# A change to a kernel

A Trainium2 kernel in Tile. Each change is traced through the code before it is run; then its result is given, and at the end why.

## The inputs

From the reference program:

~~~python
D_MODEL = 1024
BATCH = 1
SEQ = 256
DEPTH = 2
MLSTM_HEADS = 4
MLSTM_HEAD_DIM = D_MODEL // MLSTM_HEADS
MLSTM_WIDTH = MLSTM_HEADS * MLSTM_HEAD_DIM
MLSTM_CHUNK = 64
QK_CONV_WIDTH = 4
CONV_WIDTH = D_MODEL
SHORT_CONV_K = 3
D_FF = 3584
N_EXPERTS = 8
TOP_K = 2
N_DENSE = (DEPTH + 1) // 2
N_MOE = DEPTH // 2
ALPHA = (2 * DEPTH) ** 0.25
BETA = (8 * DEPTH) ** -0.25
LN_EPS = 1e-5
SPLIT_SIZES = (2 * MLSTM_WIDTH, MLSTM_WIDTH, MLSTM_WIDTH, MLSTM_HEADS, MLSTM_HEADS,
               CONV_WIDTH, CONV_WIDTH, CONV_WIDTH, D_MODEL, D_MODEL)
PROJ_WIDTH = sum(SPLIT_SIZES)
kernel_name = 'hybrid_mlstm_shortconv_moe_deepnorm'
_drawn_inputs = setup_inputs
def setup_inputs(seed: int = 0) -> dict:
    key = jax.random.key(seed)
    ks = jax.random.split(key, 20)
    f32 = jnp.float32
    nrm = lambda k, shape, scale: jax.random.normal(k, shape, f32) * scale
    D, H, W, Wc = D_MODEL, MLSTM_HEADS, MLSTM_WIDTH, CONV_WIDTH
    b_gates = jnp.concatenate(
        [nrm(ks[5], (DEPTH, H), 0.1),
         jnp.linspace(3.0, 6.0, H, dtype=f32)[None, :] + nrm(ks[6], (DEPTH, H), 0.1)], axis=-1)
    return {
        'x': nrm(ks[0], (BATCH, SEQ, D), 1.0),
        'c': nrm(ks[1], (BATCH, D), 1.0),
        'w_ada': nrm(ks[2], (DEPTH, D, 6 * D), 0.5 * D ** -0.5),
        'b_ada': nrm(ks[3], (DEPTH, 6 * D), 0.02),
        'w_in': nrm(ks[4], (DEPTH, D, PROJ_WIDTH), D ** -0.5),
        'b_gates': b_gates,
        'conv_qk': nrm(ks[7], (DEPTH, QK_CONV_WIDTH, 2 * W), QK_CONV_WIDTH ** -0.5),
        'hn_gain': 1.0 + nrm(ks[8], (DEPTH, W), 0.05),
        'conv_short': nrm(ks[9], (DEPTH, SHORT_CONV_K, Wc), SHORT_CONV_K ** -0.5),
        'w_out': nrm(ks[10], (DEPTH, D, D), BETA * D ** -0.5),
        'ln_g': 1.0 + nrm(ks[11], (DEPTH, 2, D), 0.05),
        'ln_b': nrm(ks[12], (DEPTH, 2, D), 0.02),
        'dense_w13': nrm(ks[13], (N_DENSE, D, 2 * D_FF), D ** -0.5),
        'dense_w2': nrm(ks[14], (N_DENSE, D_FF, D), BETA * D_FF ** -0.5),
        'w_router': nrm(ks[15], (N_MOE, D, N_EXPERTS), D ** -0.5),
        'moe_w13': nrm(ks[16], (N_MOE, N_EXPERTS, D, 2 * D_FF), D ** -0.5),
        'moe_w2': nrm(ks[17], (N_MOE, N_EXPERTS, D_FF, D), BETA * D_FF ** -0.5),
    }
def setup_inputs(seed=0):
    import zlib
    import numpy as np
    out = dict(_drawn_inputs(seed))
    spreads = {}
    factors = {'hn_gain': 3.098}
    for name, (base, spread) in spreads.items():
        noise = np.random.default_rng([zlib.crc32(name.encode()), seed]).standard_normal(out[name].shape)
        drawn = base * np.exp(spread * noise) if base else spread * noise
        out[name] = __import__('jax').numpy.asarray(drawn.astype(out[name].dtype))
    for name, factor in factors.items():
        out[name] = (out[name] * factor).astype(out[name].dtype)
    return out
~~~

## The kernel

This version passes the check below. Parts that the changes do not touch are left out, as marked.

~~~python
# ... lines 1 to 3 stand in the diff
from concourse import mybir
from concourse._compat import with_exitstack
from concourse.masks import make_identity
F32 = mybir.dt.float32
F32R = mybir.dt.float32r
BF = mybir.dt.bfloat16
I32 = mybir.dt.int32
AF = mybir.ActivationFunctionType
OP = mybir.AluOpType
AX = mybir.AxisListType
D = 1024
S = 256
H = 4
DH = 256
FF = 3584
NE = 8
KC = D // 128
STEPS = FF // 512
ALPHA = 4.0 ** 0.25
EPS = 1e-5
# ... lines 24 to 29 stand in the diff
SH_A, SC_A, G_A, SH_F, SC_F, G_F = range(6)
@with_exitstack
def trunk(ctx: ExitStack, tc: tile.TileContext, x, c, w_ada, b_ada, w_in, b_gates, conv_qk,
          hn_gain, conv_short, w_out, ln_g, ln_b, dense_w13, dense_w2, w_router, moe_w13,
          moe_w2, out):
    nc = tc.nc
    V, A, T, G = nc.vector, nc.scalar, nc.tensor, nc.gpsimd
    const = ctx.enter_context(tc.tile_pool(name="const", bufs=1))
    wts = ctx.enter_context(tc.tile_pool(name="wts", bufs=1))
    big = ctx.enter_context(tc.tile_pool(name="big", bufs=6))
    half = ctx.enter_context(tc.tile_pool(name="half", bufs=5))
    rows = ctx.enter_context(tc.tile_pool(name="rows", bufs=1))
    small = ctx.enter_context(tc.tile_pool(name="small", bufs=2))
    before_moe = ctx.enter_context(ExitStack())
    dense = before_moe.enter_context(tc.tile_pool(name="dense", bufs=1))
    psum = ctx.enter_context(tc.tile_pool(name="psum", bufs=8, space=bass.MemoryType.PSUM))
    def bank(shape=(128, 512), name="bank"):
        return psum.tile(list(shape), F32, tag="bank", name=name)
# ... lines 48 to 52 left out
        return half.tile(list(shape), dt, tag="h4", name=name)
    def bcast(src, n):
        return bass.AP(tensor=src.tensor, offset=src.offset, ap=[[0, 128], [1, n]])
    def split(hi, lo, src):
        A.copy(hi, src)
        V.tensor_tensor(lo, src, hi.bitcast(F32), op=OP.subtract)
# ... lines 59 to 65 left out
    def load(src):
        raw = turn("raw", NRAW, F32, 2048).rearrange("p (a b) -> p a b", a=src.shape[1])
        nc.sync.dma_start(raw, src)
        return raw
    def convert(raw):
        a = raw.shape[1]
        hi = turn("hi", NHI, F32R, 1024).rearrange("p (a b) -> p a b", a=a)
# ... lines 73 to 84 stand in the diff
    make_identity(nc, ident)
    ones = const.tile([128, 128], F32, name="ones")
    V.memset(ones, 1.0)
    neghalf = const.tile([128, 1], F32, name="neghalf")
    V.memset(neghalf, -0.5)
    cT = const.tile([128, 8], F32, name="cT")
    nc.scalar.dma_start(cT, c[0].rearrange("(p j) -> p j", j=8))
    cond = const.tile([128, 8], F32, name="cond")
    A.activation(cond, cT, AF.Silu)
# ... lines 94 to 100 stand in the diff
        T.transpose(pt[:, 0:n], r, ident[0:n, 0:n])
        A.copy(t, pt[:, 0:n])
    badaT = const.tile([128, 96], F32, name="badaT")
    rows_to_cols(badaT, 96, [(slice(0, 96), b_ada.rearrange("l (s p) -> (l s) p", p=128))])
    prm = [const.tile([128, 128], F32, name=f"prm{l}") for l in range(2)]
    bg = const.tile([64, 2], F32, name="bg")
    def params():
        V.memset(bg, 0.0)
        for l in range(2):
            rows_to_cols(prm[l], 128, [
                (slice(0, 64), conv_qk[l].rearrange("t (c p) -> (t c) p", p=128)),
                (slice(64, 88), conv_short[l].rearrange("t (c p) -> (t c) p", p=128)),
                (slice(88, 96), hn_gain[l].rearrange("(c p) -> c p", p=128)),
# ... lines 114 to 120 left out
    def ada_acc(l, s, hf, accs=None):
        c0 = s * D + hf * 512
        acc = accs or [dense.tile([128, 512], F32, tag=f"acc{i}", bufs=2 - i, name=f"acc{i}") for i in range(2)]
        for jh in range(2):
            raw = load(wada[l][:, jh * 4:jh * 4 + 4, c0:c0 + 512])
# ... lines 126 to 135 left out
    def ada_col(l, s, dst, plus, hf, accs=None):
        acc = ada_acc(l, s, hf, accs)
        def then():
            pt = bank((128, 4, 128))
# ... lines 140 to 146 left out
    def ada_row(l, s, dst, hf):
        c0 = s * D + hf * 512
# ... lines 149 to 151 left out
        def then():
            pt = bank()
# ... lines 154 to 165 left out
    def col_tasks(l, s, plus):
        dst = small.tile([128, 8], F32, tag="adac", bufs=4, name="adac")
        tasks.extend([lambda hf=hf: ada_col(l, s, dst, plus, hf) for hf in range(2)])
        return dst
    def row_tasks(l, s):
        dst = (rows if s == G_F else dense).tile([128, D], F32, tag="g1", name="g1")
        tasks.extend([lambda hf=hf: ada_row(l, s, dst, hf) for hf in range(2)])
# ... lines 173 to 175 left out
        V.tensor_scalar(t, var, EPS, None, op0=OP.add)
        G.tensor_tensor(dst, t, neghalf, op=OP.pow)
# ... lines 178 to 188 left out
        for hf in range(2):
# ... lines 190 to 196 left out
    def ln_rows(l, i, scale=None):
# ... lines 198 to 201 left out
        if scale is not None:
            A.mul(g, g, scale)
            A.mul(b, b, scale)
        return g, b
    def residual(z, g, b):
        xA = tok8("xA")
        for tb in range(2):
            G.tensor_tensor(xA[:, tb], z[:, tb], g, op=OP.mult)
            G.tensor_tensor(xA[:, tb], xA[:, tb], b, op=OP.add)
        return xA
    def fold(l, i, sc1, sh):
        g, b = lng_col(l, i)
        Gc = small.tile([128, 8], F32, tag="Gc", name="Gc")
        Bc = small.tile([128, 8], F32, tag="Bc", name="Bc")
        V.tensor_tensor(Gc, g, sc1, op=OP.mult)
# ... lines 217 to 242 stand in the diff
                for kk in range(2):
                    k = kh * 4 + k2 * 2 + kk
                    first = k == 0 and f % 2 == 0
# ... lines 246 to 255 stand in the diff
        T.matmul(o, alo, whi, start=False, stop=False)
        T.matmul(o, ahi, wlo, start=False, stop=stop)
    def proj_units(y, parts, k0, ahi, alo, start, stop):
        for tb in range(2):
            ts = slice(tb * 128, tb * 128 + 128)
            for hf in range(2):
                hs = slice(hf * 512, hf * 512 + 512)
                for i, (whi, wlo) in enumerate(parts):
                    k = k0 + i
                    passes(y[tb][hf], ahi[:, k, ts], alo[:, k, ts], whi[:, 0, hs], wlo[:, 0, hs],
                           start and i == 0, stop and i == len(parts) - 1)
    def gates(mix, l, win, hi, lo):
        gst_hi = turn("hi", NHI, F32R, 1024).rearrange("p (k m) -> p k m", m=128)
        gst_lo = turn("lo", NHI, F32R, 1024).rearrange("p (k m) -> p k m", m=128)
        G.memset(gst_hi.bitcast(F32), 0.0)
        G.memset(gst_lo.bitcast(F32), 0.0)
        grow = mix.tile([36, S], F32, name="grow")
        G.memset(grow, 0.0)
        gr = mix.tile([128, KC, 8], F32, name="graw")
        nc.scalar.dma_start(gr, win[:, :, C_IG:C_IG + 8])
        for src, dst in ((slice(4, 8), slice(0, 4)), (slice(0, 4), slice(32, 36))):
            A.copy(gst_hi[:, :, dst], gr[:, :, src])
            V.tensor_tensor(gst_lo[:, :, dst], gr[:, :, src], gst_hi[:, :, dst].bitcast(F32), op=OP.subtract)
        pg = bank()
        for k in range(KC):
# ... lines 281 to 287 stand in the diff
        A.activation(e, e, AF.Exp)
        A.activation(e, e, AF.Ln, bias=1.0)
        V.scalar_tensor_tensor(f, f, 0.0, e, op0=OP.min, op1=OP.subtract)
        V.tensor_tensor_scan(bb, ones[0:4, 0:1].to_broadcast([4, S]), f, 0.0, op0=OP.mult, op1=OP.add)
        V.tensor_tensor(r, r, bb, op=OP.subtract)
        V.tensor_tensor_scan(M, r, r, 0.0, op0=OP.max, op1=OP.max)
        V.tensor_tensor(e, bb, M, op=OP.add)
        V.tensor_copy(grow[0:4], r)
        A.activation(grow[32:36], e, AF.Exp, scale=-1.0)
        gcol = mix.tile([128, 2, 36], F32, name="gcol")
        def then():
            pc = bank((128, 2, 36))
# ... lines 300 to 303 left out
    def qk_conv(mix, cpads, l, gi, banks, dst):
        for b in range(2):
            cp = cpads[(gi * 2 + b) % 2]
            A.copy(cp[:, :, 3:3 + S], banks[b])
            for m in range(2):
                ch = gi * 4 + b * 2 + m
# ... lines 310 to 321 left out
        A.activation(W, W, AF.Exp, scale=-1.0)
# ... lines 323 to 335 left out
        for tb in range(2):
# ... lines 337 to 359 left out
    def head_out(h, hms, hmT):
        pt = bank((128, 2, S))
        for tb in range(2):
            for c in range(2):
                T.transpose(pt[:, c, tb * 128:tb * 128 + 128], hms[tb][:, c * 128:c * 128 + 128], ident)
        A.copy(hmT[:, 2 * h:2 * h + 2, :], pt)
    @with_exitstack
    def mixer(ctx, l, z, norms, Gc, Bc, xA, g1):
        mix = ctx.enter_context(tc.tile_pool(name=f"mix{l}", bufs=1))
        cpads = [mix.tile([128, 2, S + 3], F32, name=f"cpad{i}") for i in range(2)]
        upads = [mix.tile([128, 2, S + 2], F32, name=f"upad{i}") for i in range(1)]
        for t in cpads:
            G.memset(t[:, :, 0:3], 0.0)
        for t in upads:
            G.memset(t[:, :, 0:2], 0.0)
        v_ext = mix.tile([128, 2, H, DH + 1], F32, name="v_ext")
# ... lines 376 to 383 stand in the diff
        def v_out(pv, cg, tb):
            A.copy(v_ext[:, tb, 2 * cg:2 * cg + 2, 0:DH], pv)
        qk0 = None
        if norms is None:
            qk0 = group_banks()
# ... lines 389 to 402 stand in the diff
            xA = xA(z)
# ... lines 404 to 410 stand in the diff
                        make_h(tb, z, Gc, Bc, hi, lo)
                    pv = bank((128, 2, DH))
                    for k in range(KC):
                        v_passes(pv, tb, k, *parts[k // 2])
                    v_out(pv, cg, tb)
                if cg == 0:
                    xA = xA(z)
                background()
# ... lines 419 to 428 stand in the diff
        def attend(i):
            if i >= 2 and i - 2 < H:
                head_out(i - 2, hms.pop(i - 2), hmT)
            if i >= 1 and i - 1 < H:
                hms[i - 1] = head_num(mix, v_ext, i - 1, Ps.pop(i - 1), gcol)
            if i < H:
# ... lines 435 to 448 stand in the diff
                V.tensor_tensor(up[:, :, 2:2 + S], b[i], cc[:, 2 * i:2 * i + 2], op=OP.mult)
                for m in range(2):
                    ch = 64 + h2 * 4 + i * 2 + m
                    w = [prm[l][:, ch + t * 8:ch + t * 8 + 1] for t in range(3)]
                    V.tensor_scalar(cv[:, i * 2 + m], up[:, m, 0:S], w[0], None, op0=OP.mult)
                    for t in range(1, 3):
# ... lines 455 to 476 stand in the diff
            for i in range(2):
                A.activation(sa[:, 2 * i:2 * i + 2], b[i], AF.Sigmoid)
                for m in range(2):
                    ch = i * 2 + m
                    gc = 88 + h2 * 4 + ch
                    V.scalar_tensor_tensor(so[:, ch], so[:, ch], prm[l][:, gc:gc + 1], sa[:, ch],
                                           op0=OP.mult, op1=OP.mult)
                cs = slice(h2 * 4 + i * 2, h2 * 4 + i * 2 + 2)
                ls = slice(i * 2, i * 2 + 2)
                V.tensor_tensor(so[:, ls], so[:, ls], hmT[:, cs], op=OP.mult)
                V.tensor_tensor(so[:, ls], so[:, ls], cv[:, ls], op=OP.add)
# ... lines 488 to 504 stand in the diff
        def down(j, ghi, glo):
            if j == 0:
# ... lines 507 to 522 stand in the diff
                        make_h(tb, z, Gc, Bc, hi, lo)
                    ts = slice(tb * 128, tb * 128 + 128)
                    pa = bank()
                    for k in range(KC):
                        whi, wlo = parts[k // 2]
                        passes(pa, hi[:, k, ts], lo[:, k, ts], whi[:, k % 2], wlo[:, k % 2], k == 0, k == KC - 1)
                    if c0 == 0:
                        A.activation(s[:, tb], pa, AF.Silu)
                    else:
                        V.tensor_tensor(s[:, tb], pa, s[:, tb], op=OP.mult)
            ghi, glo = h4("g_hi", F32R), h4("g_lo", F32R)
            def then():
                for q in range(2):
                    pt = bank((128, 2, S))
                    for cc in range(2):
                        for tb in range(2):
                            f0 = (2 * q + cc) * 128
                            T.transpose(pt[:, cc, tb * 128:tb * 128 + 128], s[:, tb, f0:f0 + 128], ident)
                    split(ghi[:, 2 * q:2 * q + 2], glo[:, 2 * q:2 * q + 2], pt)
            second.append(then)
            return ghi, glo
# ... lines 544 to 555 stand in the diff
                V.tensor_tensor(s[:, ls], b[i], s[:, ls], op=OP.mult)
                split(ghi[:, ls], glo[:, ls], s[:, ls])
            background()
            down(*prev)
            prev = (j, ghi, glo)
        background_all()
        down(*prev)
        gb = ln_rows(l, 1, ALPHA)
        return [lambda z, tb=tb: norm(tb, y[tb], xA, g1, z) for tb in range(2)], gb
    def moe_input(norms, Gc, Bc):
        z, hf = tok8("z"), t8("hf")
        for tb in range(2):
            norms[tb](z)
            for q in range(2):
                pt = bank((128, 4, 128))
                for cc in range(4):
                    ch = q * 4 + cc
                    T.transpose(pt[:, cc], z[:, tb, ch * 128:ch * 128 + 128], ident)
# ... lines 574 to 583 stand in the diff
        const = ctx.enter_context(tc.tile_pool(name="mconst", bufs=1))
        small = ctx.enter_context(tc.tile_pool(name="msmall", bufs=2))
        xgs = ctx.enter_context(tc.tile_pool(name="xgs", bufs=1))
        wr = const.tile([128, KC, NE], F32, name="wr")
        nc.scalar.dma_start(wr, kview(w_router[0]))
        iota8 = const.tile([128, 2, NE], F32, name="iota8")
        G.iota(iota8, pattern=[[0, 2], [1, NE]], base=0, channel_multiplier=0, allow_small_or_imprecise_dtypes=True)
# ... lines 591 to 596 left out
        before = const.tile([128, 128], BF, name="before")
        V.memset(before, 1.0)
        G.affine_select(before, before, pattern=[[1, 128]], compare_op=OP.is_gt, fill=0.0, base=0,
                        channel_multiplier=-1)
        ones_b = const.tile([128, 128], BF, name="ones_b")
        V.memset(ones_b, 1.0)
        zhi, zlo = tok8("z_hi", F32R), tok8("z_lo", F32R)
        for tb in range(2):
# ... lines 605 to 610 left out
        pt = bank((128, 2, NE))
        for tb in range(2):
# ... lines 613 to 627 left out
        V.tensor_tensor(mask, oh[0], oh[1], op=OP.add)
        pp = bank((128, 3, NE))
        for o, parts in ((2, ((ones_b, 0), (ones_b, 1))), (0, ((before, 0),)), (1, ((ones_b, 0), (before, 1)))):
# ... lines 631 to 634 left out
        V.tensor_tensor(e2, m[1], m[0], op=OP.subtract)
        A.activation(e2, e2, AF.Exp)
        V.tensor_scalar(p[1], e2, 1.0, None, op0=OP.add)
        V.reciprocal(p[0], p[1])
        V.tensor_tensor(p[1], e2, p[0], op=OP.mult)
# ... lines 640 to 642 left out
        V.tensor_tensor(gate, oh[0], oh[1], op=OP.add)
# ... lines 644 to 650 left out
        def order():
# ... lines 652 to 668 left out
            cs = const.tile([128, NR], F32, name="cs")
# ... lines 670 to 686 left out
                             lo_pool.tile([128, 2 * D], F32R, tag=tag, name="x_lo"))
            return sets[odd]
        def gather(blocks, odd):
            n = len(blocks)
            Dm = small.tile([128, 2, n, 128], F32R, tag="Dm", bufs=1, name="Dm")
            for tb in range(2):
# ... lines 693 to 716 stand in the diff
            pt = bank()
            for tb in range(2):
                t = small.tile([128, 128], F32, tag="Gt", name="Gt")
                V.tensor_scalar(t, slot, pc[:, tb], gc[:, tb], op0=OP.is_equal, op1=OP.mult)
                T.transpose(pt[:, tb * 128:tb * 128 + 128], t, ident)
            gs = small.tile([128, 1], F32, tag="gs", bufs=4, name="gs")
            V.tensor_reduce(gs, pt[:, 0:S], axis=AX.X, op=OP.add)
            DT = small.tile([128, S], F32R, tag="DT", bufs=3, name="DT")
            V.tensor_scalar(DT, pt[:, 0:S], 0.0, None, op0=OP.is_gt)
            return gs, DT
        def block_passes(o, hi, lo, whi, wlo, start, stop):
            if lo is None:
                T.matmul(o, hi, whi, start=start, stop=False)
# ... lines 730 to 744 stand in the diff
                                block_passes(pa[i], hi[:, k], None if lo is None else lo[:, k], whi[:, kk],
                                             wlo[:, kk], k == 0, k == KC - 1)
                for i, (hi, lo, bl) in enumerate(xs):
                    src, dst = pa[i], s[i]
                    if lo is None:
                        t = small.tile([128, 512], F32, tag="ms", bufs=3, name="mt")[0:64]
                        A.copy(t, src[64:128])
                        V.tensor_tensor(t, src[0:64], t, op=OP.add)
                        src, dst = t, dst[0:64]
                    if c0 < FF:
                        A.activation(dst, src, AF.Silu)
                    else:
                        V.tensor_tensor(dst, src, dst, op=OP.mult)
            return s
        def turned(xs, s):
            out_ = []
            for i, (hi, lo, bl) in enumerate(xs):
                n = 64 if lo is None else 128
                pt = bank((128, 4, n))
                for cc in range(4):
                    T.transpose(pt[:, cc], s[i][0:n, cc * 128:cc * 128 + 128], ident[0:n, 0:n])
                ghi = small.tile([128, 4, 128], F32R, tag="mg_hi", bufs=3, name="mg_hi")
                if lo is None:
                    split(ghi[:, :, 0:64], ghi[:, :, 64:128], pt)
                    out_.append((ghi, None))
                else:
                    glo = small.tile([128, 4, 128], F32R, tag="mg_lo", bufs=2, name="mg_lo")
# ... lines 772 to 781 stand in the diff
                            hs = slice(hf_ * 512, hf_ * 512 + 512)
                            block_passes(y[hf_], ghi[:, cc], None if glo is None else glo[:, cc], whi[:, 0, hs],
                                         wlo[:, 0, hs], j == 0 and cc == 0, j == STEPS - 1 and cc == 3)
        def combine(y, gs, DT):
            yhi = h4("y_hi", F32R, (128, 2, 512))
            ylo = h4("y_lo", F32R, (128, 2, 512))
            for hf_ in range(2):
                t = small.tile([128, 512], F32, tag="ms", bufs=3, name="yf")
                V.scalar_tensor_tensor(t, y[hf_], gs, g1[:, hf_ * 512:hf_ * 512 + 512], op0=OP.mult, op1=OP.mult)
                split(yhi[:, hf_], ylo[:, hf_], t)
            def then():
                for tb in range(2):
                    for hf_ in range(2):
                        po = bank()
                        ts = slice(tb * 128, tb * 128 + 128)
                        T.matmul(po, DT[:, ts], yhi[:, hf_], start=True, stop=False)
                        T.matmul(po, DT[:, ts], ylo[:, hf_], start=False, stop=True)
                        a = acc[:, tb, hf_ * 512:hf_ * 512 + 512]
                        V.tensor_tensor(a, po, a, op=OP.add)
            return then
        def col(t, e):
            return t[:, :, e:e + 1]
        def dyn(w, e):
            return w[0][bass.ds(e, 1)].rearrange("o (c p) n -> p (o c) n", p=128)
# ... lines 806 to 822 stand in the diff
                gs_ = turned(xs, s)
                if j == 0:
# ... lines 825 to 831 stand in the diff
        regs = [nc.values_load(ints[0:1, r:r + 1], engines=[mybir.EngineType.SP], min_val=0, max_val=last)
                for r in range(NR)]
        w13_r, w2_r = [dyn(moe_w13, r) for r in regs], [dyn(moe_w2, r) for r in regs]
# ... lines 835 to 851 stand in the diff
            def pair(r):
                if r < NR:
                    nxt[:] = gather([(col(pos_r, i), col(gate_r, i), slots[0], False) for i in (r, r + 1)],
                                    (r + 1) // 2 + 1)
# ... lines 856 to 863 stand in the diff
            ctr = const.tile([128, 1], F32, name="ctr")
            V.memset(ctr, 0.0)
            V.memset(gate0[:, :, last:NE], 0.0)
            with tc.For_i(0, NE, 1) as e:
                one = small.tile([128, 2, NE], F32, tag="one", name="one")
                V.tensor_scalar(one, iota8, ctr, None, op0=OP.is_equal)
                pg = small.tile([128, 3, 2, 1], F32, tag="pg", name="pg")
                for i, src in enumerate((pos, gate0, gate)):
                    t = small.tile([128, 2, NE], F32, tag="one2", name="one2")
                    V.tensor_tensor(t, one, src, op=OP.mult)
                    V.tensor_reduce(pg[:, i], t, axis=AX.X, op=OP.add)
                V.tensor_scalar(ctr, ctr, 1.0, None, op0=OP.add)
# ... lines 876 to 886 stand in the diff
        for tb in range(2):
            r = acc[:, tb].rearrange("p (a b) -> p a b", a=2)
            st = small.tile([128, 2, 6], F32, tag="fst", name="fst")
            for hf_ in range(2):
                stats(st, r, hf_)
            mv, rstd = mean_rstd(st)
            nm = small.tile([128, 1], F32, tag="nm", name="nm")
            V.scalar_tensor_tensor(nm, mv[:, 0:1], -1.0, rstd, op0=OP.mult, op1=OP.mult)
            for hf_ in range(2):
                hs = slice(hf_ * 512, hf_ * 512 + 512)
                o = acc[:, tb, hs]
                A.activation(o, o, AF.Identity, bias=nm, scale=rstd)
# ... lines 899 to 904 stand in the diff
        for s, dst, plus in ((SH_A, sh0, 0.0), (SC_A, sc0, 1.0)):
            a = h4("accs", F32, (128, 2, 512))
            parts.append(ada_col(0, s, dst, plus, hf, [a[:, 0], a[:, 1]]))
        for then in parts:
            then()
    def first_residual(z):
        xA = tok8("xA")
        V.tensor_scalar(xA, z, ALPHA, None, op0=OP.mult)
        return xA
    norms = None
    for l in range(2):
        if l == 0:
            Gc, Bc, res = sc0, sh0, first_residual
        else:
            z = tok8("z")
            Gc, Bc = fold(0, 1, sc1, sh)
            res = lambda z, gb=gb: residual(z, *gb)
        g1 = row_tasks(l, G_A)
        sh, sc1 = col_tasks(l, SH_F, 0.0), col_tasks(l, SC_F, 1.0)
        if l == 1:
            g1f = row_tasks(l, G_F)
        norms, gb = mixer(l, z, norms, Gc, Bc, res, g1)
        Gc, Bc = fold(l, 0, sc1, sh)
# ... lines 928 to 934 stand in the diff
            moe(z, hf, gb, Gc, Bc, l, g1f)
_INS = ['x', 'c', 'w_ada', 'b_ada', 'w_in', 'b_gates', 'conv_qk', 'hn_gain', 'conv_short', 'w_out', 'ln_g',
        'ln_b', 'dense_w13', 'dense_w2', 'w_router', 'moe_w13', 'moe_w2']
_OUTS = [((1, 256, 1024), 'float32')]
def kernel(**inputs):
    import numpy as _np
    import concourse.bacc as _bacc
    import concourse.tile as _tile
    from concourse import mybir as _mybir
    from concourse.bass_utils import run_bass_kernel_spmd as _run
    nc = _bacc.Bacc("TRN2", target_bir_lowering=False, num_devices=1)
    arrays, args = {}, []
    for name in _INS:
        a = _np.ascontiguousarray(inputs[name])
        arrays[f"in_{name}_dram"] = a
        args.append(nc.dram_tensor(f"in_{name}_dram", a.shape, _mybir.dt.from_np(a.dtype), kind="ExternalInput").ap())
    for i, (shape, dtype) in enumerate(_OUTS):
        dt = _mybir.dt.from_np(_np.dtype(dtype))
        args.append(nc.dram_tensor(f"out_{i}_dram", shape, dt, kind="ExternalOutput").ap())
# ... lines 954 to 956 left out
    got = tuple(r.results[0][f"out_{i}_dram"] for i in range(len(_OUTS)))
    return got[0]
~~~

## The check

Each version is built for the chip and then run in the instruction-level simulator with its race detector on. The run must end, and the outputs must be finite and agree with the reference within bounds. A version can fail by a data race, a semaphore race, a deadlock, NaN or inf, wrong values, a read of memory that it has not written, or a refusal by the build. The simulator fills memory that was never written with NaN and refuses most reads of bytes that still belong to an earlier tile. Tile gives a tile its slot at its first write; tiles of one tag take their slots in the order in which the code first writes them, while other ready work may be reordered; a deadlock over slots is found when the kernel is built.

## Change 1, to the kernel above

~~~diff
--- before.py
+++ after.py
@@ -1,3 +1,4 @@
+from collections import deque
 from contextlib import ExitStack
 import concourse.bass as bass
 import concourse.tile as tile
@@ -24,6 +25,7 @@
 OFF = 1000.0
 NRAW = 5
 NHI = 6
+AHEAD = 3
 NR = NE - 1
 C_QK, C_V, C_O, C_IG, C_FG = 0, 2048, 3072, 4096, 4100
 C_CB, C_CC, C_CX, C_GA, C_GB = 4104, 5128, 6152, 7176, 8200
@@ -73,12 +75,28 @@
         lo = turn("lo", NHI, F32R, 1024).rearrange("p (a b) -> p a b", a=a)
         split(hi, lo, raw)
         return hi, lo
-    def converts(raw):
+    def halves(raw):
         n = raw.shape[1] // 2
-        for i in range(2):
-            yield convert(raw[:, i * n:i * n + n])
-    def unit(src):
-        return converts(load(src))
+        return [raw[:, i * n:i * n + n] for i in range(2)]
+    plan, loaded, made = deque(), deque(), deque()
+    def load_ahead(n):
+        while len(loaded) < n and plan:
+            loaded.extend(halves(load(plan.popleft())))
+    def convert_ahead(n):
+        while len(made) < n and (loaded or plan):
+            load_ahead(1)
+            made.append(convert(loaded.popleft()))
+    def unit(ahead=AHEAD):
+        for _ in range(2):
+            convert_ahead(1)
+            yield made.popleft()
+            convert_ahead(ahead)
+    def two_units():
+        return [hl for _ in range(2) for hl in unit(NHI - 4)]
+    def cols(w, c0):
+        return [w[:, kh * 4:kh * 4 + 4, c0:c0 + 512] for kh in range(2)]
+    def rows_of(w, k0, n=2):
+        return [w[:, k0 + 2 * u:k0 + 2 * u + 2, :] for u in range(n)]
     def kview(w):
         return w.rearrange("(c p) n -> p c n", p=128)
     ident = const.tile([128, 128], F32, name="ident")
@@ -94,7 +112,7 @@
     z = tok8("z_in")
     nc.scalar.dma_start(z, x[0].rearrange("(t p) d -> p t d", p=128))
     def rows_to_cols(t, n, srcs):
-        r = small.tile([128, 256], F32, tag="hf", bufs=3, name="prow")[0:n, 0:128]
+        r = small.tile([128, 512], F32, tag="hf", bufs=2, name="prow")[0:n, 0:128]
         for d, src in srcs:
             nc.scalar.dma_start(r[d], src)
         pt = bank()
@@ -217,26 +235,30 @@
         V.tensor_tensor(Bc, b, sc1, op=OP.mult)
         V.tensor_tensor(Bc, Bc, sh, op=OP.add)
         return Gc, Bc
-    def affine_parts(hi, lo, src, g, b):
-        n = src.shape[-1]
-        A.activation(hi, src, AF.Identity, bias=b, scale=g)
-        t = small.tile([128, 256], F32, tag="hf", bufs=3, name="hf")
-        V.tensor_scalar(t[:, 0:n], src, g, b, op0=OP.mult, op1=OP.add)
-        V.tensor_tensor(lo, t[:, 0:n], hi.bitcast(F32), op=OP.subtract)
+    def affine_tile(n, m):
+        return small.tile([128, 512], F32, tag="hf", bufs=2, name="hf").rearrange("p (a b) -> p a b", a=n)[:, :, 0:m]
+    def affine(dst, src, g, b, on_act):
+        if on_act:
+            A.activation(dst, src, AF.Identity, bias=b, scale=g)
+        else:
+            V.tensor_scalar(dst, src, g, b, op0=OP.mult, op1=OP.add)
     def make_h(tb, z, Gc, Bc, hi, lo, qs=(0, 1)):
         s = slice(tb * 128, tb * 128 + 128)
         for q in qs:
             pt = bank((128, 4, 128))
+            t = affine_tile(4, 128)
             for cc in range(4):
                 ch = q * 4 + cc
                 T.transpose(pt[:, cc], z[:, tb, ch * 128:ch * 128 + 128], ident)
             for cc in range(4):
                 ch = q * 4 + cc
-                affine_parts(hi[:, ch, s], lo[:, ch, s], pt[:, cc], Gc[:, ch:ch + 1], Bc[:, ch:ch + 1])
+                affine(t[:, cc], pt[:, cc], Gc[:, ch:ch + 1], Bc[:, ch:ch + 1], (tb if len(qs) == 1 else q) == 0)
+            cs = slice(q * 4, q * 4 + 4)
+            split(hi[:, cs, s], lo[:, cs, s], t)
     def group_banks():
         return [bank((128, 2, S), name="grp") for _ in range(2)]
-    def group_half(out_, w, c0, hi, lo, kh):
-        for k2, (whi, wlo) in enumerate(unit(w[:, kh * 4:kh * 4 + 4, c0:c0 + 512])):
+    def group_half(out_, hi, lo, kh):
+        for k2, (whi, wlo) in enumerate(unit()):
             for f in range(4):
                 o = out_[f // 2][:, f % 2, :]
                 fs = slice(f * 128, f * 128 + 128)
@@ -246,10 +268,10 @@
                     T.matmul(o, whi[:, kk, fs], hi[:, k], start=first, stop=False, skip_group_check=True)
                     T.matmul(o, whi[:, kk, fs], lo[:, k], start=False, stop=False, skip_group_check=True)
                     T.matmul(o, wlo[:, kk, fs], hi[:, k], start=False, stop=k == KC - 1, skip_group_check=True)
-    def group(w, c0, hi, lo):
+    def group(hi, lo):
         out_ = group_banks()
         for kh in range(2):
-            group_half(out_, w, c0, hi, lo, kh)
+            group_half(out_, hi, lo, kh)
         return out_
     def passes(o, ahi, alo, whi, wlo, start, stop):
         T.matmul(o, ahi, whi, start=start, stop=False)
@@ -281,7 +303,8 @@
             T.matmul(pg[:, 0:S], gst_hi[:, k], hi[:, k], start=k == 0, stop=False)
             T.matmul(pg[:, 0:S], gst_hi[:, k], lo[:, k], start=False, stop=False)
             T.matmul(pg[:, 0:S], gst_lo[:, k], hi[:, k], start=False, stop=k == KC - 1)
-        f, e, bb, r, M = (mix.tile([4, S], F32, name=n) for n in ("gf", "ge", "gb", "gr", "gM"))
+        f, e, bb, r = (mix.tile([4, S], F32, name=n) for n in ("gf", "ge", "gb", "gr"))
+        M = f
         V.tensor_scalar(f, pg[0:4, 0:S], bg[0:4, l:l + 1], None, op0=OP.add)
         A.activation(r, pg[32:36, 0:S], AF.Identity, bias=bg[32:36, l:l + 1])
         V.scalar_tensor_tensor(e, f, -1.0, f, op0=OP.mult, op1=OP.min)
@@ -376,8 +399,6 @@
         G.memset(v_ext[:, :, :, DH:DH + 1], 1.0)
         win = kview(w_in[l])
         hi, lo = t8("h_hi", F32R), t8("h_lo", F32R)
-        def v_unit(cg, kh):
-            return unit(win[:, kh * 4:kh * 4 + 4, C_V + cg * 512:C_V + cg * 512 + 512])
         def v_passes(pv, tb, k, whi, wlo):
             ts = slice(tb * 128, tb * 128 + 128)
             passes(pv, hi[:, k, ts], lo[:, k, ts], whi[:, k % 2], wlo[:, k % 2], k == 0, k == KC - 1)
@@ -389,14 +410,15 @@
             pvs = [[bank((128, 2, DH)) for _ in range(2)] for _ in range(2)]
             for kh in range(2):
                 cond_half(kh)
+                expect_start(kh)
                 for tb in range(2):
                     make_h(tb, z, Gc, Bc, hi, lo, (kh,))
                 for cg in range(2):
-                    for k2, hl in enumerate(v_unit(cg, kh)):
+                    for k2, hl in enumerate(unit()):
                         for tb in range(2):
                             for kk in range(2):
                                 v_passes(pvs[cg][tb], tb, kh * 4 + k2 * 2 + kk, *hl)
-                group_half(qk0, win, C_QK, hi, lo, kh)
+                group_half(qk0, hi, lo, kh)
             for cg in range(2):
                 for tb in range(2):
                     v_out(pvs[cg][tb], cg, tb)
@@ -404,7 +426,7 @@
             params()
         else:
             for cg in range(2):
-                parts = [hl for kh in range(2) for hl in v_unit(cg, kh)]
+                parts = two_units()
                 for tb in range(2):
                     if cg == 0:
                         norms[tb](z)
@@ -419,10 +441,10 @@
         M, gcol, gates_then = gates(mix, l, win, hi, lo)
         q, k = t8("q"), t8("k")
         for gi in range(4):
-            b = qk0 if gi == 0 and qk0 else group(win, C_QK + gi * 512, hi, lo)
+            b = qk0 if gi == 0 and qk0 else group(hi, lo)
             qk_conv(mix, cpads, l, gi, b, (q, k)[gi // 2])
             background(False)
-            if gi == 0:
+            if gi == 1:
                 gates_then()
         hmT = t8("hmT")
         Ps, hms = {}, {}
@@ -435,14 +457,13 @@
                 Ps[i] = head_scores(mix, i, q, k, M, gcol)
             background()
         for h2 in range(2):
-            o = h2 * 512
             i0 = 6 * h2
-            b = group(win, C_CC + o, hi, lo)
+            b = group(hi, lo)
             cc = h4("cc")
             for i in range(2):
                 A.copy(cc[:, 2 * i:2 * i + 2], b[i])
             attend(i0)
-            b = group(win, C_CX + o, hi, lo)
+            b = group(hi, lo)
             cv = h4("cv")
             for i in range(2):
                 up = upads[0]
@@ -455,22 +476,22 @@
                         V.scalar_tensor_tensor(cv[:, i * 2 + m], up[:, m, t:t + S], w[t], cv[:, i * 2 + m],
                                                op0=OP.mult, op1=OP.add)
             attend(i0 + 1)
-            b = group(win, C_CB + o, hi, lo)
+            b = group(hi, lo)
             for i in range(2):
                 V.tensor_tensor(cv[:, 2 * i:2 * i + 2], b[i], cv[:, 2 * i:2 * i + 2], op=OP.mult)
             attend(i0 + 2)
-            b = group(win, C_GB + o, hi, lo)
+            b = group(hi, lo)
             sg = h4("sg")
             for i in range(2):
                 A.activation(sg[:, 2 * i:2 * i + 2], b[i], AF.Sigmoid)
             V.tensor_tensor(cv, cv, sg, op=OP.mult)
             attend(i0 + 3)
-            b = group(win, C_O + o, hi, lo)
+            b = group(hi, lo)
             so = h4("so")
             for i in range(2):
                 A.activation(so[:, 2 * i:2 * i + 2], b[i], AF.Sigmoid)
             attend(i0 + 4)
-            b = group(win, C_GA + o, hi, lo)
+            b = group(hi, lo)
             if h2 == 0:
                 mhi, mlo = t8("m_hi", F32R), t8("m_lo", F32R)
             sa = h4("sa")
@@ -488,17 +509,14 @@
                 split(mhi[:, cs], mlo[:, cs], so[:, ls])
             attend(i0 + 5)
         background_all()
-        wo = kview(w_out[l])
         y = [[bank() for _ in range(2)] for _ in range(2)]
         for u in range(2):
-            for i, hl in enumerate(unit(wo[:, 2 * u:2 * u + 2, :])):
+            for i, hl in enumerate(unit()):
                 proj_units(y, [hl], 2 * u + i, mhi, mlo, u == 0 and i == 0, False)
-        parts = [hl for u in (2, 3) for hl in unit(wo[:, 2 * u:2 * u + 2, :])]
-        proj_units(y, parts, 4, mhi, mlo, False, True)
+        proj_units(y, two_units(), 4, mhi, mlo, False, True)
         gb = ln_rows(l, 0, ALPHA)
         return [lambda z, tb=tb: norm(tb, y[tb], xA, g1, z) for tb in range(2)], gb
-    def ffn(w13, w2, norms, gb, Gc, Bc, l, g1):
-        a13, a2 = kview(w13), kview(w2)
+    def ffn(norms, gb, Gc, Bc, l, g1):
         z = tok8("z")
         hi, lo = t8("h_hi", F32R), t8("h_lo", F32R)
         y = []
@@ -507,16 +525,14 @@
                 y.extend([bank() for _ in range(2)] for _ in range(2))
             if j < STEPS - 1:
                 for u in range(2):
-                    f0 = j * 4 + 2 * u
-                    for i, hl in enumerate(unit(a2[:, f0:f0 + 2, :])):
+                    for i, hl in enumerate(unit()):
                         proj_units(y, [hl], 2 * u + i, ghi, glo, j == 0 and u == 0 and i == 0, False)
             else:
-                parts = [hl for u in range(2) for hl in unit(a2[:, j * 4 + 2 * u:j * 4 + 2 * u + 2, :])]
-                proj_units(y, parts, 0, ghi, glo, False, True)
+                proj_units(y, two_units(), 0, ghi, glo, False, True)
         def up_tokens():
             s = h4("s", F32, (128, 2, 512))
             for c0 in (0, FF):
-                parts = [hl for kh in range(2) for hl in unit(a13[:, kh * 4:kh * 4 + 4, c0:c0 + 512])]
+                parts = two_units()
                 for tb in range(2):
                     if c0 == 0:
                         norms[tb](z)
@@ -544,12 +560,12 @@
         prev = (0, *up_tokens())
         xA = residual(z, *gb)
         for j in range(1, STEPS):
-            b = group(a13, j * 512, hi, lo)
+            b = group(hi, lo)
             background(False)
             s = h4("s")
             for i in range(2):
                 A.activation(s[:, 2 * i:2 * i + 2], b[i], AF.Silu)
-            b = group(a13, FF + j * 512, hi, lo)
+            b = group(hi, lo)
             ghi, glo = h4("g_hi", F32R), h4("g_lo", F32R)
             for i in range(2):
                 ls = slice(2 * i, 2 * i + 2)
@@ -574,10 +590,7 @@
                 for cc in range(4):
                     ch = q * 4 + cc
                     d, g, b = hf[:, ch, tb * 128:tb * 128 + 128], Gc[:, ch:ch + 1], Bc[:, ch:ch + 1]
-                    if cc % 2:
-                        A.activation(d, pt[:, cc], AF.Identity, bias=b, scale=g)
-                    else:
-                        V.tensor_scalar(d, pt[:, cc], g, b, op0=OP.mult, op1=OP.add)
+                    affine(d, pt[:, cc], g, b, q == 0)
         return z, hf
     @with_exitstack
     def moe(ctx, z, hf, gb, Gc, Bc, l, g1):
@@ -693,24 +706,27 @@
                 for i, (pc, gc, slot, narrow) in enumerate(blocks):
                     V.tensor_scalar(Dm[:, tb, i], slot, pc[:, tb], None, op0=OP.is_equal)
             hi, lo = (t.rearrange("p (k n s) -> p k n s", k=KC, s=128)[:, :, 0:n] for t in xset(odd))
-            for ch in range(KC):
-                pt = bank()
-                o = pt[:, 0:n * 128]
-                i = 0
-                for tb in range(2):
-                    for zz in (zhi, zlo):
-                        T.matmul(o, zz[:, tb, ch * 128:ch * 128 + 128], Dm[:, tb].rearrange("p n s -> p (n s)"),
-                                 start=i == 0, stop=i == 3)
-                        i += 1
-                g, b = Gc[:, ch:ch + 1], Bc[:, ch:ch + 1]
+            for c2 in range(KC // 2):
+                t = affine_tile(2, n * 128)
+                cs = slice(2 * c2, 2 * c2 + 2)
+                for i2 in range(2):
+                    ch = 2 * c2 + i2
+                    pt = bank()
+                    o = pt[:, 0:n * 128]
+                    i = 0
+                    for tb in range(2):
+                        for zz in (zhi, zlo):
+                            T.matmul(o, zz[:, tb, ch * 128:ch * 128 + 128],
+                                     Dm[:, tb].rearrange("p n s -> p (n s)"), start=i == 0, stop=i == 3)
+                            i += 1
+                    affine(t[:, i2], o, Gc[:, ch:ch + 1], Bc[:, ch:ch + 1], i2 == 0)
                 if any(bl[3] for bl in blocks):
                     for i, bl in enumerate(blocks):
                         w = 64 if bl[3] else 128
-                        d = hi[:, ch, i, 64:128] if bl[3] else lo[:, ch, i]
-                        affine_parts(hi[:, ch, i, 0:w], d, pt[:, i * 128:i * 128 + w], g, b)
+                        d = hi[:, cs, i, 64:128] if bl[3] else lo[:, cs, i]
+                        split(hi[:, cs, i, 0:w], d, t[:, :, i * 128:i * 128 + w])
                 else:
-                    affine_parts(hi[:, ch].rearrange("p n s -> p (n s)"), lo[:, ch].rearrange("p n s -> p (n s)"), o,
-                                 g, b)
+                    split(hi[:, cs].rearrange("p c n s -> p c (n s)"), lo[:, cs].rearrange("p c n s -> p c (n s)"), t)
             return [(hi[:, :, i], None if bl[3] else lo[:, :, i], bl) for i, bl in enumerate(blocks)]
         def back(block):
             pc, gc, slot, narrow = block
@@ -730,15 +746,12 @@
                 T.matmul(o, hi, wlo, start=False, stop=stop)
             else:
                 passes(o, hi, lo, whi, wlo, start, stop)
-        ready = []
-        def next_unit(src):
-            return ready.pop(0)() if ready else unit(src)
-        def up(w13, j, xs):
+        def up(j, xs):
             s = [small.tile([128, 512], F32, tag="ms", bufs=3, name="ms") for _ in xs]
             for c0 in (j * 512, FF + j * 512):
                 pa = [bank() for _ in xs]
                 for kh in range(2):
-                    for k2, (whi, wlo) in enumerate(next_unit(w13[:, kh * 4:kh * 4 + 4, c0:c0 + 512])):
+                    for k2, (whi, wlo) in enumerate(unit()):
                         for i, (hi, lo, bl) in enumerate(xs):
                             for kk in range(2):
                                 k = kh * 4 + k2 * 2 + kk
@@ -772,10 +785,9 @@
                     split(ghi, glo, pt)
                     out_.append((ghi, glo))
             return out_
-        def down(w2, j, ys, gs_):
+        def down(j, ys, gs_):
             for u in range(2):
-                f0 = j * 4 + 2 * u
-                for kk, (whi, wlo) in enumerate(next_unit(w2[:, f0:f0 + 2, :])):
+                for kk, (whi, wlo) in enumerate(unit()):
                     for y, (ghi, glo) in zip(ys, gs_):
                         cc = 2 * u + kk
                         for hf_ in range(2):
@@ -806,17 +818,17 @@
         last = NE - 1
         prev = None
         def finish(pv):
-            w2, j, ys, bk, gs_ = pv
+            j, ys, bk, gs_ = pv
             if j == 0:
                 ys.extend([bank(), bank()] for _ in gs_)
-            down(w2, j, ys, gs_)
+            down(j, ys, gs_)
             if j == STEPS - 1:
                 for y, b_ in zip(ys, bk):
                     second.append(combine(y, *b_))
-        def expert(prev, w13, w2, xs, at_2):
+        def expert(prev, xs, at_2):
             ys = []
             for j in range(STEPS):
-                s = up(w13, j, xs)
+                s = up(j, xs)
                 background()
                 if prev is not None:
                     finish(prev)
@@ -825,7 +837,7 @@
                     bk = [back(bl) for _, _, bl in xs]
                 if j == 2:
                     at_2()
-                prev = (w2, j, ys, bk, gs_)
+                prev = (j, ys, bk, gs_)
             return prev
         x_last = gather([(col(pos, last), col(gate, last), slots[0], False)], 0)
         order()
@@ -835,17 +847,15 @@
         def rank0():
             pc, gc = col(pos_r, 0), col(gate_r, 0)
             return gather([(pc, gc, slots[0], False), (pc, gc, slots[2], True)], 1)
-        made = []
-        prev = expert(None, kview(moe_w13[0, last]), kview(moe_w2[0, last]), x_last, lambda: made.extend(rank0()))
+        x_first = []
+        prev = expert(None, x_last, lambda: x_first.extend(rank0()))
         finish(prev)
         background()
         prev = None
-        first = [w13_r[0][:, kh * 4:kh * 4 + 4, c0 + j * 512:c0 + j * 512 + 512]
-                 for j in range(2) for c0 in (0, FF) for kh in range(2)]
-        for i, src in enumerate(first[0:NHI // 2 + NRAW]):
-            raw = load(src)
-            parts = list(converts(raw)) if i < NHI // 2 else None
-            ready.append(lambda raw=raw, parts=parts: parts or converts(raw))
+        for w13, w2 in zip(w13_r, w2_r):
+            plan.extend(ffn_units(w13, w2))
+        convert_ahead(NHI)
+        load_ahead(2 * NRAW)
         other = nc.values_load(ints[0:1, NR:NE], min_val=0, max_val=1)
         with tc.If(other < 1) as cond_:
             nxt = []
@@ -856,8 +866,8 @@
             for r in range(NR):
                 if r % 2 == 1:
                     xs2 = list(nxt)
-                xs = made if r == 0 else [xs2[(r - 1) % 2]]
-                prev = expert(prev, w13_r[r], w2_r[r], xs, lambda: pair(r + 1) if r % 2 == 0 else None)
+                xs = x_first if r == 0 else [xs2[(r - 1) % 2]]
+                prev = expert(prev, xs, lambda: pair(r + 1) if r % 2 == 0 else None)
             finish(prev)
             background()
         with cond_.Else():
@@ -876,11 +886,12 @@
                 bls = [(pg[:, 0], pg[:, 1 + i], slots[i], False) for i in range(2)]
                 xs = gather(bls, 0)
                 ys = []
+                plan.extend(ffn_units(dyn(moe_w13, e), dyn(moe_w2, e), 0))
                 for j in range(STEPS):
-                    gs_ = turned(xs, up(dyn(moe_w13, e), j, xs))
+                    gs_ = turned(xs, up(j, xs))
                     if j == 0:
                         ys = [[bank(), bank()] for _ in bls]
-                    down(dyn(moe_w2, e), j, ys, gs_)
+                    down(j, ys, gs_)
                 for y, bl in zip(ys, bls):
                     combine(y, *back(bl))()
         g, b = ln_rows(l, 1)
@@ -899,6 +910,28 @@
                 V.tensor_tensor(o, o, g[:, hs], op=OP.mult)
                 V.tensor_tensor(o, o, b[:, hs], op=OP.add)
                 nc.sync.dma_start(out[0].rearrange("(t p) d -> p t d", p=128)[:, tb, hs], o)
+    def ffn_units(w13, w2, lag=1):
+        out_ = []
+        for j in range(STEPS + lag):
+            if j < STEPS:
+                out_ += cols(w13, j * 512) + cols(w13, FF + j * 512)
+            if j >= lag:
+                out_ += rows_of(w2, (j - lag) * 4)
+        return out_
+    def mixer_units(l):
+        win = kview(w_in[l])
+        out_ = [u for cg in range(2) for u in cols(win, C_V + cg * 512)]
+        out_ += [u for gi in range(4) for u in cols(win, C_QK + gi * 512)]
+        out_ += [u for h2 in range(2) for c0 in (C_CC, C_CX, C_CB, C_GB, C_O, C_GA) for u in cols(win, c0 + h2 * 512)]
+        return out_ + rows_of(kview(w_out[l]), 0, 4)
+    def expect_start(kh):
+        us = mixer_units(0)
+        plan.extend([us[kh], us[2 + kh], us[4 + kh]])
+        if kh == 1:
+            plan.extend(us[6:])
+            plan.extend(ffn_units(kview(dense_w13[0]), kview(dense_w2[0])))
+            plan.extend(mixer_units(1))
+            plan.extend(ffn_units(kview(moe_w13[0, NE - 1]), kview(moe_w2[0, NE - 1])))
     sh0, sc0 = (small.tile([128, 8], F32, tag="adac", bufs=4, name="adac") for _ in range(2))
     def cond_half(hf):
         parts = []
@@ -928,7 +961,7 @@
         if l == 0:
             g1f = row_tasks(l, G_F)
             sh, sc1 = col_tasks(1, SH_A, 0.0), col_tasks(1, SC_A, 1.0)
-            norms, gb = ffn(dense_w13[0], dense_w2[0], norms, gb, Gc, Bc, l, g1f)
+            norms, gb = ffn(norms, gb, Gc, Bc, l, g1f)
         else:
             z, hf = moe_input(norms, Gc, Bc)
             before_moe.close()
~~~

### Trace

1. Hunks in order.
- Adds `deque` and `AHEAD = 3`.
- `converts`/`unit(src)` become queues `plan`, `loaded`, `made`. `unit()` takes no source and prefetches into "raw" (NRAW 5) and "hi"/"lo" (NHI 6) through `turn`. Adds `two_units`, `cols`, `rows_of`.
- `prow`, tag "hf": [128,256]×3 becomes [128,512]×2.
- `affine_parts` becomes `affine_tile`, `affine` and one `split` per four chunks; `group` loses its source.
- `gates`: `M = f`.
- `mixer`: `v_unit` removed, `expect_start(kh)` added, `gates_then` moves to `gi == 1`, groups use the plan.
- `ffn`: sources removed.
- `moe_input`: engine picked by `q`.
- `gather`: two channels per `affine_tile`.
- MoE: `ready` removed; plan filled before `tc.If` and again inside `For_i`; list renamed `x_first`.
- Adds `ffn_units`, `mixer_units`, `expect_start`.

2. Does the plan order match consumption up to the `If`? `mixer_units` gives us[0..3] = V (cg, kh), us[4..11] = QK, then 24 conv/gate units, then 4 `w_out` units. Layer 0, kh=0 consumes V(0,0), V(1,0), QK0 half 0 = us[0], us[2], us[4]; kh=1 takes us[1], us[3], us[5]; us[6:] starts at gi=1, since gi=0 uses `qk0`. The group order CC, CX, CB, GB, O, GA matches the tuple. `ffn_units` with lag 1 gives up0, up1, down0, …, up6, down5, down6. `ffn` runs `up_tokens`, then two groups and `down(*prev)` per j, then a last `down`. `expert` runs `up(j)` before `finish(prev)`, and `finish(prev)` closes the last expert. These agree.

3. Does the order match inside the `If`? The plan holds, per rank r, up0, up1, down0, …, up6, down5, down6, and then rank r+1's up0. The consumer differs at the boundary: `prev = expert(prev, xs, ...)` carries `prev` over, with no `finish` between ranks. At r=1, j=0, `s = up(j, xs)` runs before `finish(prev)`. Consumption is therefore up6(r0), down5(r0), up0(r1), down6(r0), while the plan supplies down6(r0), up0(r1).

4. Following the boundary r0→r1. `up(0)` draws four units: (c0=0, kh0), (c0=0, kh1), (c0=FF, kh0), (c0=FF, kh1). It receives two `rows_of` units of rank 0's w2, then two `cols` units. A `rows_of` unit has shape [128,2,1024]; `halves` takes n=1, so `convert` returns `hi` with a=1, shape [128,1,1024]. `up` uses `whi[:, kk]` for kk in 0, 1.
- kk=0 gives a moving operand [128,1024] against `pa[i]`, a bank of [128,512]. The Trainium skill, page "PSUM — Partial Sum Buffer", allows one matmul at most 512 output columns, one bank.
- kk=1 indexes a dimension of size 1.

The first matmul at r=1, j=0 has an illegal operand, met while the kernel is traced. Were it accepted, `down` would next take `whi[:, 0, 512:1024]` from a [128,2,512] unit, also out of range. This fault is independent of schedule and data, because both branches of the `If` are built.

5. Slot rings before that point. The body of `turn` is left out, so whether it returns pool tiles or views of fixed buffers is not settled here; the count holds either way. In `unit()` with ahead 3, steady state: `made` holds 3, one is popped, the consumer emits its matmuls at the yield, and `convert_ahead(3)` refills afterwards. At most 4 of 6 "hi" entries are live. In `two_units` with ahead 2: entry with `made` = a,b,c. Pop a leaves b,c with no convert; pop b converts d; pop c converts e; pop d converts f. The parts a–d plus e,f make 6 = NHI. The next convert, g, is emitted after a's matmuls. The ring fits exactly.

6. Raw ring shared with `ada_acc`, which calls `load` directly. `load_ahead(1)` loads only when `loaded` is empty, so at most one half waits unconverted. A background task adds two raws per `ada_acc`. Between two units at most a task or two runs; `background_all` may run more, and its task count depends on lines left out. At `cond_half(1)` the plan is empty: us[0], us[2], us[4] were fully converted, so its four loads overwrite nothing pending. A possible fault remains at `background_all` only, unproven.

7. State before the `If`. After the last expert the queues are empty. `convert_ahead(6)` loads and converts three raws; `load_ahead(10)` loads five more, reusing the three converted ones, eight raws in all as before. With lag 1 the seventh and eighth units are up1 (j=1) halves, still w13, so the order up to down0 is sound.

8. The `Else` branch. If the `If` trace completed, every unit would be consumed (28+14 units per rank supplied and drawn), leaving the queues empty. `ffn_units(..., 0)` gives up j, down j, matching the loop body, and prefetching ends when the plan empties, so no prefetched tile crosses the back edge. This branch is consistent.

9. `make_h` and PSUM banks. All four `affine` calls on one `pt` use the same flag, so a single engine reads each bank: `tb == 0` for single-q calls, `q == 0` otherwise. `t` is [128,4,128], 512 elements, fully written before `split` reads it. `hi[:, cs, s]` has the same shape. `affine_tile` is allocated before the transposes but takes its slot at its first write; two slots, each released after its `split`, cause no cycle. `Gc[:, ch]` for ch in kh·4..kh·4+3 is written by `cond_half(kh)` as before.

10. `gather`. With n=1, `t` is [128,2,256][:, :, 0:128]; with n=2 it is the full 256 columns. Each `pt` is read by one engine. The narrow split reads `t[:, :, 128:192]`, inside the written range, into `hi[:, cs, 1, 0:64]` and `[64:128]`. Shapes agree at [128,2,64].

11. `M = f`. `f` is last read by the scan into `bb`; the scan into `M` follows on VectorE, and Tile tracks the write-after-read on that tile. `e = bb + M` and `head_scores` need only `M`. Correct. `gates_then` at gi=1 still precedes `attend(0)`, the first printed use of `gcol`.

12. Space. Tag "hf" grows from 3×1 KiB to 2×2 KiB, by 1 KiB per partition; `gM` goes away, 1 KiB in `mix`. The total cannot be formed from the printed lines.

13. Ranking. The mismatch of steps 3 and 4 is certain: at r=1, j=0 a w2 unit of shape [128,1,1024] reaches `up`, giving a 1024-wide moving operand for one bank and an index past a dimension of size 1. It arises during the build, before any simulation, so it precedes the merely possible raw overwrite of step 6. The forecast is a refusal by the build.

Verdict before the run: the build refuses it (chance of passing: 3 in 100).

### Result

The version was refused by the build.

~~~text
AssertionError: matmul output free dimension mismatch: expected 1024 (rhs free dimension), but got 512
  line 831, in expert: s = up(j, xs)
  line 758, in up: block_passes(pa[i], hi[:, k], None if lo is None else lo[:, k], whi[:, kk],
  line 748, in block_passes: passes(o, hi, lo, whi, wlo, start, stop)
  line 277, in passes: T.matmul(o, ahi, whi, start=start, stop=False)
~~~

## Trying a fix

Steps 3 and 4 found it: line 831's `up` in `expert` draws rank 0's last `rows_of` unit. The message's 1024 is that unit's moving width, 512 the `pa[i]` bank's. Each next rank's first four units must precede the preceding rank's last two in `plan`.

~~~diff
--- before.py
+++ after.py
@@ -853,6 +853,12 @@
         background()
         prev = None
+        chained = []
         for w13, w2 in zip(w13_r, w2_r):
-            plan.extend(ffn_units(w13, w2))
+            us = ffn_units(w13, w2)
+            if chained:
+                chained[-2:] = us[0:4] + chained[-2:]
+                us = us[4:]
+            chained.extend(us)
+        plan.extend(chained)
         convert_ahead(NHI)
         load_ahead(2 * NRAW)
~~~

At each of the six rank boundaries the plan now gives up6, down5, the next rank's up0, then down6, as `expert` draws them. The total stays 7 times 42 units, so the queues end empty before the `Else`. The first eight prefetched units are unchanged. What remains is whatever the early refusal hid: the 1 KiB growth of tag "hf", the left-out body of `turn`, and slot order in the rings. Those look sound, so a pass is likely. Chance of passing: 84 in 100.

The patched version passed the check.

The build now accepts every unit at its consumer, and the run shows that nothing the refusal hid fails the check. A run takes one branch of the `tc.If`, and which one it took is not printed, so the order across ranks is confirmed by value only if that was the first. The patched version was not run on a chip. Tag "hf", the rings and the left-out `turn` were not tested singly. The patch cures the fault and gives up nothing of the change. The cause names "rank 0's last `rows_of` unit", but the refused operand came from the last but one: two were queued, and `up` drew the earlier first.

## Why change 1 failed

The rule that decides is the build's own: outside DoubleRow mode, a matmul output's free dimension must equal that of rhs. The units from `unit()` are taken by position, so nothing else ties a unit to its consumer. Before the change, `up` and `down` each named their own slice of the weights; only the eight units in `ready` were taken by position, and rank 0's first two `up` calls used them all. So carrying `prev` across ranks could not hand either of them the other's unit.

On a chip. The build refuses this version, so no program exists and nothing reaches a chip.

The trace in hindsight. Steps 3 and 4 decided it. Step 4 cited the one-bank limit; the build objected instead to the mismatch between rhs and output, on the same operand.

Step 7 holds on recount: six converts use up three loads, `load_ahead(10)` adds five, and the eight units are up0 and up1.

Steps 5, 6 and 12 rested on left-out lines (`turn`, the background tasks, pool totals). The patched version keeps that ring logic, and the raw overwrite feared at `background_all` did not show in the simulator.

To carry over. When weight loads move into a shared queue consumed by position, list the producer's order and the consumer's order side by side at every loop boundary, especially where a lagged stage carries over from one outer trip to the next.
